# A change to a kernel

A Trainium2 kernel in Tile. Each change is traced through the code before it is run; then its result is given, and at the end why.

## The inputs

From the reference program:

~~~python
D_MODEL = 1024
BATCH = 1
SEQ = 1024
DEPTH = 2
MEM_LEN = 256
BRANCH_WIDTH = D_MODEL // 2
N_BRANCH = 3
DA_QK_DIM = 64
DA_V_DIM = 2 * DA_QK_DIM
DA_WIDTH = BRANCH_WIDTH
DA_HEADS = DA_WIDTH // DA_V_DIM
DA_QK_WIDTH = 2 * DA_HEADS * DA_QK_DIM
RW_HEAD = 64
RW_WIDTH = BRANCH_WIDTH
RW_HEADS = RW_WIDTH // RW_HEAD
RW_DECAY_LORA = 64
RW_AAA_LORA = 64
RW_SHIFT_WIDTH = 3 * RW_WIDTH + RW_DECAY_LORA + RW_AAA_LORA
MU_SPLITS = (RW_WIDTH, 2 * RW_WIDTH, 3 * RW_WIDTH, 3 * RW_WIDTH + RW_DECAY_LORA)
CA_HEADS = 4
CA_WIDTH = BRANCH_WIDTH
CA_HEAD_DIM = CA_WIDTH // CA_HEADS
ROPE_THETA = 500000.0
ROPE_FRAC = 4
Q_BLOCK = 128
NORM_EPS = 1e-6
GN_EPS = 64e-5
IN_SIZES = (
    DA_QK_WIDTH, DA_QK_WIDTH, DA_WIDTH, DA_WIDTH,
    RW_WIDTH, RW_WIDTH, RW_WIDTH, RW_DECAY_LORA, RW_AAA_LORA,
    RW_WIDTH,
    CA_WIDTH, CA_WIDTH,
    N_BRANCH * D_MODEL,
)
IN_WIDTH = sum(IN_SIZES)
IN_SPLITS = tuple(sum(IN_SIZES[:i + 1]) for i in range(len(IN_SIZES) - 1))
def setup_inputs(seed: int = 0) -> dict:
    key = jax.random.key(seed)
    ks = jax.random.split(key, 24)
    L = DEPTH
    n = lambda k, shape, s: s * jax.random.normal(k, shape, jnp.float32)
    return {
        'x': n(ks[0], (BATCH, SEQ, D_MODEL), 1.0),
        'mem': n(ks[1], (BATCH, MEM_LEN, D_MODEL), 1.0),
        'norm_g': 1.0 + n(ks[2], (L, D_MODEL), 0.05),
        'mem_norm_g': 1.0 + n(ks[3], (L, D_MODEL), 0.05),
        'w_in': n(ks[4], (L, D_MODEL, IN_WIDTH), D_MODEL ** -0.5),
        'w_mem_kv': n(ks[5], (L, D_MODEL, 2 * CA_WIDTH), D_MODEL ** -0.5),
        'da_q_norm': 1.0 + n(ks[6], (L, DA_QK_DIM), 0.05),
        'da_k_norm': 1.0 + n(ks[7], (L, DA_QK_DIM), 0.05),
        'da_lambda': n(ks[8], (L, 4, DA_QK_DIM), 0.1),
        'da_subln': 1.0 + n(ks[9], (L, DA_V_DIM), 0.05),
        'rw_mu': jax.random.uniform(ks[10], (L, RW_SHIFT_WIDTH), jnp.float32),
        'rw_w0': -3.0 + n(ks[11], (L, RW_WIDTH), 1.0),
        'rw_w_up': n(ks[12], (L, RW_DECAY_LORA, RW_WIDTH), 0.1),
        'rw_a0': n(ks[13], (L, RW_WIDTH), 0.1),
        'rw_a_up': n(ks[14], (L, RW_AAA_LORA, RW_WIDTH), RW_AAA_LORA ** -0.5),
        'rw_k_k': 0.85 + n(ks[15], (L, RW_WIDTH), 0.05),
        'rw_k_a': 1.0 + n(ks[16], (L, RW_WIDTH), 0.05),
        'rw_r_k': n(ks[17], (L, RW_HEADS, RW_HEAD), 0.1),
        'rw_ln_g': 1.0 + n(ks[18], (L, RW_WIDTH), 0.05),
        'rw_ln_b': n(ks[19], (L, RW_WIDTH), 0.02),
        'ca_q_norm': 1.0 + n(ks[20], (L, CA_HEAD_DIM), 0.05),
        'ca_k_norm': 1.0 + n(ks[21], (L, CA_HEAD_DIM), 0.05),
        'w_branch': n(ks[22], (L, N_BRANCH, BRANCH_WIDTH, D_MODEL), BRANCH_WIDTH ** -0.5),
        'w_out': n(ks[23], (L, D_MODEL, D_MODEL), D_MODEL ** -0.5),
    }
def setup_inputs(seed=0):
    import zlib
    import numpy as np
    out = dict(_drawn_inputs(seed))
    spreads = {}
    factors = {'mem_norm_g': 8.0,
     'da_q_norm': 3.146,
     'da_k_norm': 3.028,
     'da_lambda': 3.619,
     'da_subln': 3.262,
     'rw_a0': 3.156,
     'rw_k_k': 3.698,
     'rw_ln_b': 6.058,
     'ca_q_norm': 8.0,
     'ca_k_norm': 8.0}
    for name, (base, spread) in spreads.items():
        noise = np.random.default_rng([zlib.crc32(name.encode()), seed]).standard_normal(out[name].shape)
        drawn = base * np.exp(spread * noise) if base else spread * noise
        out[name] = __import__('jax').numpy.asarray(drawn.astype(out[name].dtype))
    for name, factor in factors.items():
        out[name] = (out[name] * factor).astype(out[name].dtype)
    return out
~~~

## The kernel

This version passes the check below. Parts that the changes do not touch are left out, as marked.

~~~python
import math
from contextlib import ExitStack
import numpy as np
import concourse.bass as bass
import concourse.tile as tile
from concourse import mybir
from concourse._compat import with_exitstack
F32 = mybir.dt.float32
F32R = mybir.dt.float32r
BF16 = mybir.dt.bfloat16
I32 = mybir.dt.int32
AF = mybir.ActivationFunctionType
ALU = mybir.AluOpType
AX = mybir.AxisListType
P = 128
S = 1024
D = 1024
DEPTH = 2
NK = D // P
M = 256
NT = S // P
C = 64
EPS = 1e-6
GN_EPS = 64e-5
EH = math.exp(-0.5)
NEG = -1e30
# ... lines 27 to 30 left out
_sizes = dict(g=8, mg=8, mu=13, w0=4, a0=4, kk=4, ka=4, rk=4, lg=4, lb=4,
              caq=1, cak=1, daq=1, dak=1, sub=1)
PC, _o = {}, 0
for _k, _n in _sizes.items():
    PC[_k] = (_o, _o + _n)
    _o += _n
NPAR = _o
# ... lines 38 to 40 left out
    CC[_k] = (_o, _o + _n)
    _o += _n
NCON = _o
def constants():
    c = np.zeros((P, NCON), np.float32)
    def part(name):
        return c[:, CC[name][0]:CC[name][1]]
# ... lines 48 to 64 stand in the diff
    ang = (np.arange(S, dtype=np.float32)[None, :] * inv[:, None]).astype(np.float32).astype(np.float64)
# ... lines 66 to 72 stand in the diff
    f = {k: np.asarray(v) for k, v in inp.items()}
    def tiles(w):
        k, c = w.shape[1:]
        return np.ascontiguousarray(w.reshape(L, k // P, P, c // P, P).transpose(0, 3, 2, 1, 4))
    def col(a, n):
        return a.reshape(L, n, P).transpose(0, 2, 1)
    def twice(a):
        return np.concatenate([a, a], axis=1)[:, :, None]
    lam = np.broadcast_to(f["da_lambda"].reshape(L, 1, 256), (L, P, 256))
    par = np.concatenate([
# ... lines 83 to 85 left out
        twice(f["da_q_norm"]), twice(f["da_k_norm"]), f["da_subln"][:, :, None]], axis=2)
    con, att = constants()
    wb = f["w_branch"].reshape(L, 3, 4, P, 4, 256).transpose(0, 1, 4, 3, 2, 5)
    return {
        "xT": np.ascontiguousarray(f["x"][0].T.reshape(NK, P, S)),
        "memT": np.ascontiguousarray(f["mem"][0].T.reshape(NK, P, M).transpose(1, 0, 2)),
        "par": np.ascontiguousarray(par),
        "lam": np.ascontiguousarray(lam),
        "lora": np.ascontiguousarray(np.concatenate([f["rw_w_up"], f["rw_a_up"]], axis=1)),
        "w_in": tiles(f["w_in"]),
        "w_mem": tiles(f["w_mem_kv"]),
        "w_branch": np.ascontiguousarray(wb),
        "w_out": tiles(f["w_out"]),
        "con": con,
        "att": att,
    }
@with_exitstack
def trunk(ctx, tc, io, out, layers=DEPTH, dump=None):
    nc = tc.nc
    PSUM, DRAM = bass.MemoryType.PSUM, bass.MemoryType.DRAM
    cp = ctx.enter_context(tc.tile_pool(name="cp", bufs=1))
    lp = ctx.enter_context(tc.tile_pool(name="lp", bufs=1))
    hp = ctx.enter_context(tc.tile_pool(name="hp", bufs=1))
    wp = ctx.enter_context(tc.tile_pool(name="wp", bufs=2))
    tp = ctx.enter_context(tc.tile_pool(name="tp", bufs=3))
    dp = ctx.enter_context(tc.tile_pool(name="dp", bufs=1, space=DRAM))
    pj = ctx.enter_context(tc.tile_pool(name="pj", bufs=2, space=PSUM))
    pa = ctx.enter_context(tc.tile_pool(name="pa", bufs=2, space=PSUM))
    pu = ctx.enter_context(tc.tile_pool(name="pu", bufs=1, space=PSUM))
    pg = ctx.enter_context(tc.tile_pool(name="pg", bufs=3, space=PSUM))
    con = cp.tile([P, NCON], F32, name="con")
    nc.sync.dma_start(con, io["con"])
    par = cp.tile([P, DEPTH, NPAR], F32, name="par")
# ... lines 119 to 122 left out
    ones = cp.tile([P, 1], F32, name="ones")
    nc.vector.memset(ones, 1.0)
    neh = cp.tile([P, 1], F32, name="neh")
    nc.vector.memset(neh, -0.5 * EH)
    def ttv(o, a, b, op, eng=None):
        (eng or nc.vector).tensor_tensor(o, a, b, op=op)
    def stt(o, a, s, b, op0, op1):
        nc.vector.scalar_tensor_tensor(o, a, s, b, op0=op0, op1=op1)
    def split(hi, lo, src, eng=None):
        nc.scalar.activation(hi, src, AF.Copy)
        ttv(lo, src, hi.bitcast(F32), ALU.subtract, eng)
    def rsqrt(o, ms, n, scale, eps, post=1.0, tag="rs"):
        v = tp.tile([P, 16], F32, name="rs_v", tag=tag + "_v")[:, :n]
        t = tp.tile([P, 16], F32, name="rs_t", tag=tag + "_t")[:, :n]
        i = tp.tile([P, 16], I32, name="rs_i", tag=tag + "_i")[:, :n]
        nc.vector.tensor_scalar(v, ms, scale, eps, op0=ALU.mult, op1=ALU.add)
        nc.vector.tensor_scalar(i, v.bitcast(I32), 1, None, op0=ALU.arith_shift_right)
        nc.vector.tensor_scalar(i, i, -1, 0x5F3759DF, op0=ALU.mult, op1=ALU.add)
        y = i.bitcast(F32)
        for k in range(3):
            ttv(t, y, y, ALU.mult)
            stt(t, t, -0.5, v, ALU.mult, ALU.mult)
            if k < 2:
                stt(y, t, 1.5, y, ALU.add, ALU.mult)
            else:
                stt(o, t, 1.5, y, ALU.add, ALU.mult)
        if post != 1.0:
            nc.vector.tensor_scalar(o, o, post, None, op0=ALU.mult)
    def weight(src, eng=None, wp=wp):
        raw = wp.tile([P, 8 * P], F32, name="w_raw", tag="w_raw")
        hi = wp.tile([P, 8 * P], F32R, name="w_hi", tag="w_hi")
        lo = wp.tile([P, 8 * P], F32R, name="w_lo", tag="w_lo")
        nc.sync.dma_start(raw, src.rearrange("p k c -> p (k c)"))
        with tc.high_priority():
            split(hi, lo, raw, eng or nc.gpsimd)
        return (hi.rearrange("p (k c) -> p k c", k=src.shape[1]),
                lo.rearrange("p (k c) -> p k c", k=src.shape[1]))
    def product(ps, w, act, nk, cols, toks):
# ... lines 161 to 167 stand in the diff
        return slice(h * 512, h * 512 + 512)
    def project(h, l, j, take, eng=None):
        w = weight(io["w_in"][l, j], eng)
        for hf in range(2):
            ps = pj.tile([P, 512], F32, name="ps_pj", tag="pj")
            product(ps, w, h, NK, slice(0, P), half(hf))
            with tc.high_priority():
                take(hf, ps)
    def transpose(o, i):
        nc.tensor.transpose(o, i, ident)
    def token_sums(ps, sq, n, rhs, first=True, last=True):
        c = rhs.shape[-1]
        for j in range(n):
            nc.tensor.matmul(ps[:, j * c:(j + 1) * c], sq[:, j * P:(j + 1) * P], rhs,
                             start=first and j == 0, stop=last, skip_group_check=True)
    def spread(ps, col, n, c):
        b = tp.tile([P, 512], F32, name="spread", tag="t512")
        bv = b[:, :n * P].rearrange("p (j c f) -> p j c f", j=n, c=c)
        nc.scalar.copy(bv, col.rearrange("p (j c) -> p j c", c=c).unsqueeze(3).to_broadcast([P, n, c, P // c]))
        for j in range(n):
            nc.tensor.matmul(ps[:, j * P:(j + 1) * P], b[:, j * P:(j + 1) * P], ident,
                             start=j == 0, stop=True, skip_group_check=True)
    def pcol(l, name, i=0):
# ... lines 191 to 196 stand in the diff
        rsqrt(r, ss[:, :4], 4, 1.0 / D, EPS)
        rb = pg.tile([P, 512], F32, name="ps_rb", tag="g")
        spread(rb, r, 4, 1)
        rbs = tp.tile([P, 512], F32, name="rbs", tag="t512")
        nc.scalar.copy(rbs, rb)
        for k in range(NK):
            t = tp.tile([P, 512], F32, name="h_t", tag="t512")
            stt(t, x1[:, k, :], pcol(l, "g", k), rbs, ALU.mult, ALU.mult)
            split(hh[:, k, half(hf)], hl[:, k, half(hf)], t, nc.gpsimd if k % 3 == 2 else nc.vector)
    def squares(ss, x, k):
        sq = tp.tile([P, 512], F32, name="sq", tag="t512")
        nc.scalar.activation(sq, x, AF.Square)
        token_sums(ss, sq, 4, ones, first=k == 0, last=k == NK - 1)
    def prepare(l):
        q = {}
        q["lora"] = lp.tile([P, 512], F32, name="lora", tag="lora")
        nc.sync.dma_start(q["lora"], io["lora"][l])
        m = lp.tile([P, 13 + 8 + 8 + 4 + 8 + 8], F32, name="misc", tag="misc")
        o = 0
        def take(n):
            nonlocal o
            o += n
            return m[:, o - n:o]
        def pc(name):
            return par[:, l, PC[name][0]:PC[name][1]]
        q["omu"] = take(13)
        nc.vector.tensor_scalar(q["omu"], pc("mu"), -1.0, 1.0, op0=ALU.mult, op1=ALU.add)
        q["hw0"], q["ha0"] = take(4), take(4)
        nc.vector.tensor_scalar(q["hw0"], pc("w0"), 0.5, None, op0=ALU.mult)
        nc.vector.tensor_scalar(q["ha0"], pc("a0"), 0.5, None, op0=ALU.mult)
        q["hka"], q["oka"] = take(4), take(4)
        nc.vector.tensor_scalar(q["hka"], pc("ka"), 0.5, None, op0=ALU.mult)
# ... lines 229 to 236 stand in the diff
        e2, nlam = take(2), take(1)
        lt = tp.tile([P, 512], F32, name="lam", tag="t512")
        nc.sync.dma_start(lt[:, :256], io["lam"][l])
        lv = lt[:, :256].rearrange("p (a b d) -> p a b d", a=2, b=2)
        pr = lt[:, 256:384].rearrange("p (a d) -> p a d", a=2)
        ttv(pr, lv[:, :, 0, :], lv[:, :, 1, :], ALU.mult)
        nc.vector.tensor_reduce(e2, pr, axis=AX.X, op=ALU.add)
        nc.scalar.activation(e2, e2, AF.Exp)
# ... lines 245 to 292 stand in the diff
            nc.scalar.activation(th, ps, AF.Tanh, scale=0.5)
            stt(th, th, 1.0, ps, ALU.add, ALU.mult)
            nc.gpsimd.dma_start(z_d[n, i][:, half(hf)], th)
        project(h, l, j, take)
    def shifted(l, q, mp, mi, hf, ps, carry, o):
        m = mp.tile([P, 513], F32, name="sh_m", bufs=2)
        if hf == 0:
            nc.gpsimd.memset(m[:, 0:1], 0.0)
        else:
            nc.scalar.copy(m[:, 0:1], carry)
        nc.scalar.activation(m[:, 1:513], ps, AF.Identity, scale=pcol(l, "mu", mi))
        if hf == 0:
            nc.scalar.copy(carry, m[:, 512:513])
        stt(o, ps, q["omu"][:, mi:mi + 1], m[:, 0:512], ALU.mult, ALU.add)
    def lora_inputs(l, q, h, mp):
        lw = mp.tile([P, S], F32, name="lw", bufs=1)
        carry = mp.tile([P, 1], F32, name="carry", bufs=4)
        def take(hf, ps):
            shifted(l, q, mp, 12, hf, ps, carry, lw[:, half(hf)])
            nc.scalar.activation(lw[0:64, half(hf)], lw[0:64, half(hf)], AF.Tanh)
        project(h, l, T_LORA, take)
        return lw
    def rwkv_prepare(l, q, h, ch, mp, lw, p):
# ... lines 316 to 318 left out
        for n, t in (("k", T_RWK), ("v", T_RWV), ("r", T_RWR)):
            x[n] = mp.tile([P, S], F32, name=f"sh_{n}", bufs=1)
            carry = mp.tile([P, 1], F32, name="carry", bufs=4)
            project(h, l, t + p, lambda hf, ps: shifted(l, q, mp, "rkv".index(n) * 4 + p, hf, ps, carry,
                                                        x[n][:, half(hf)]))
        for hf in range(2):
            r, k, v = (x[n][:, half(hf)] for n in "rkv")
            cols = slice(p * P, p * P + P)
            pw = pg.tile([P, 512], F32, name="ps_lo", tag="g")
            nc.tensor.matmul(pw, q["lora"][0:64, cols], lw[0:64, half(hf)], start=True, stop=True)
# ... lines 329 to 348 left out
            sq = mp.tile([P, 512], F32, name="r_sq", bufs=1)
            nc.scalar.activation(sq, k, AF.Square, scale=pcol(l, "kk", p))
            ss = pg.tile([P, 512], F32, name="ps_ss", tag="g")
# ... lines 352 to 355 left out
            rb = pg.tile([P, 512], F32, name="ps_rb", tag="g")
# ... lines 357 to 373 left out
            for c4 in range(2):
                for hd in range(2):
                    rows = slice(hd * 64, hd * 64 + 64)
# ... lines 377 to 395 left out
            nc.scalar.copy(vv[0:64, 0], pv[0:64])
            nc.scalar.copy(vv[0:64, 1], pv[64:128])
        return sc, ra, kn, vu, bv, dc
    def rwkv_run(l, q, mp, p, sc, ra, kn, vu, bv, dc):
        scv = sc.rearrange("p c h t -> p t (c h)")
        lt_t = mp.tile([P, 1024], F32, name="inv_l", bufs=1)
        xt = mp.tile([P, 1024], F32, name="inv_x", bufs=1)
        ut = mp.tile([P, 512], F32, name="inv_u", bufs=1)
# ... lines 404 to 411 left out
        for kx in range(31):
            n, w = 31 - kx, kx // 2 + 1
            u = ut[:, :n * w].rearrange("p (a b) -> p a b", b=w)
            ttv(u, lt[:, kx + 1:, kx:kx + 1].to_broadcast([P, n, w]),
                xe[:, kx:kx + 1, :w].to_broadcast([P, n, w]), ALU.mult)
            ttv(xe[:, kx + 1:, :w], xe[:, kx + 1:, :w], u, ALU.add)
# ... lines 418 to 421 left out
        hs = lt_t[96:128].rearrange("p (n j) -> p n j", j=32)
        ph = [pa.tile([P, 512], F32, name="ps_h", tag="a") for _ in range(2)]
# ... lines 424 to 427 left out
        for b in range(2):
            nc.scalar.copy(lt_t[96:128, half(b)], ph[b][96:128, :])
        nc.vector.transpose(scv[64:96, 64:96, :], xt[0:32])
        nc.vector.transpose(scv[96:128, 96:128, :], xt[32:64])
        ph = [pa.tile([P, 512], F32, name="ps_h", tag="a") for _ in range(2)]
        for n in range(32):
            nc.tensor.matmul(ph[n // 16][64:96, (n % 16) * 32:(n % 16) * 32 + 32], hs[:, n, :], scn[96:128, n, 96:128],
# ... lines 435 to 441 stand in the diff
        st = None
        for c in range(16):
            hf, ci = c // 8, c % 8
            v, r = vu[hf], ra[hf]
            a = pa.tile([P, 512], F32, name="ps_a", tag="a")
            for hd in range(2):
                hc = slice(hd * 64, hd * 64 + 64)
                nc.tensor.matmul(a[:, hc], sc[0:64, c, hd, :], v[0:64, ci, hc], start=hd == 0, stop=False,
                                 skip_group_check=True)
            if st is not None:
                nc.tensor.matmul(a[:, :P], r[:, ci, :], st, start=False, stop=False, skip_group_check=True)
            z = mp.tile([P, P], F32, name="cz", bufs=2)
            nc.vector.tensor_copy(z[64:128, :], a[64:128, :P])
            u = pu.tile([P, 512], F32, name="ps_u", tag="u")
            for hd in range(2):
                hc = slice(hd * 64, hd * 64 + 64)
                nc.tensor.matmul(u[64:128, hc], sc[64:128, c, hd, 64:128], z[64:128, hc], start=hd == 0, stop=True,
                                 skip_group_check=True)
            nc.vector.tensor_copy(v[64:128, ci, :], u[64:128, :P])
            if c < 15:
                for hd in range(2):
                    hc = slice(hd * 64, hd * 64 + 64)
                    nc.tensor.matmul(u[hc, P:P + 64], kn[hf][:, ci, hc], v[:, ci, hc], start=hd == 0, stop=True,
                                     skip_group_check=True)
                s2 = sts[c % 2]
                dcc = dc[hf][:, ci:ci + 1]
                if st is not None:
                    sd = mp.tile([P, P], F32, name="sd", bufs=1)
                    nc.vector.tensor_scalar(sd, st, dcc, None, op0=ALU.mult)
                for hd in range(2):
                    hc = slice(hd * 64, hd * 64 + 64)
                    if st is None:
                        nc.vector.tensor_scalar(s2[hc, hc], u[hc, P:P + 64], dcc[hc], None, op0=ALU.mult)
                    else:
                        stt(s2[hc, hc], u[hc, P:P + 64], dcc[hc], sd[hc, hc], ALU.mult, ALU.add)
                st = s2
            for hd in range(2):
                hc = slice(hd * 64, hd * 64 + 64)
                nc.tensor.matmul(a[0:64, hc], sc[64:128, c, hd, 0:64], v[64:128, ci, hc], start=False, stop=True,
# ... lines 481 to 493 stand in the diff
        nc.sync.dma_start(zs, z_d[1, p])
        for hf in range(2):
# ... lines 496 to 502 stand in the diff
            nc.gpsimd.dma_start(y_d[1, p][:, half(hf)], y)
    def cross_prepare(l, q, h, mp, i):
        qT = mp.tile([P, S], F32, name="cq", bufs=2)
        ss = pu.tile([P, 512], F32, name="ps_ss", tag="u")
        def take(hf, ps):
            sq = tp.tile([P, 512], F32, name="sq", tag="t512")
            nc.scalar.copy(qT[:, half(hf)], ps)
            nc.scalar.activation(sq, ps, AF.Square)
            token_sums(ss[:, hf * 4:], sq, 4, ones, first=hf == 0)
        project(h, l, T_CAQ + i, take)
        es = mp.tile([P, NT], F32, name="ces", bufs=2)
        rsqrt(es, ss[:, :NT], NT, 1.0 / P, EPS, post=P ** -0.5)
        return qT, es
    def cross_run(mp, kT, vm, i, qT, es):
        zs = mp.tile([P, S], F32, name="zs", bufs=1)
        nc.sync.dma_start(zs, z_d[2, i])
        pT = [mp.tile([P, S], F32, name="dwT", bufs=2) for _ in range(2)]
        for t2 in range(4):
            ps = pg.tile([P, 512], F32, name="ps_c", tag="g")
            for u in range(2):
                t = t2 * 2 + u
                nc.tensor.matmul(ps[:, u * M:u * M + M], qT[:, t * P:t * P + P], kT[:, i, :], start=True, stop=True)
# ... lines 525 to 527 left out
            nc.vector.tensor_reduce(mx, pv, axis=AX.X, op=ALU.max)
            stt(mx, mx, -1.0, es[:, t2 * 2:t2 * 2 + 2], ALU.mult, ALU.mult)
            e = mp.tile([P, 2, M], F32, name="ce", bufs=2)
            for u in range(2):
                t = t2 * 2 + u
                nc.scalar.activation(e[:, u, :], pv[:, u, :], AF.Exp, scale=es[:, t:t + 1], bias=mx[:, u:u + 1],
# ... lines 534 to 536 left out
                nc.vector.tensor_scalar(e[:, u, :], e[:, u, :], ls[:, u:u + 1], None, op0=ALU.mult)
            pt = pa.tile([P, 512], F32, name="ps_t", tag="a")
            for u in range(2):
                for m in range(2):
                    transpose(pt[:, (m * 2 + u) * P:(m * 2 + u + 1) * P], e[:, u, m * P:m * P + P])
            for m in range(2):
                nc.vector.tensor_copy(pT[m][:, t2 * 256:t2 * 256 + 256], pt[:, m * 256:m * 256 + 256])
        for hf in range(2):
# ... lines 545 to 559 stand in the diff
                nc.scalar.activation(g[:, half(hf)], ps, AF.Identity, scale=pcol(l, "da" + n))
                nc.scalar.activation(sq, ps, AF.Square)
                token_sums(ss[:, hf * 8:], sq, 4, hind, first=hf == 0)
            project(h, l, tl + i, take)
            if n == "q":
                rsqrt(es.rearrange("p t c -> p (t c)"), ss[:, :16], 16, 1.0 / 64, EPS, post=0.125)
            else:
                r = mp.tile([P, 16], F32, name="dkr", bufs=2)
                rsqrt(r, ss[:, :16], 16, 1.0 / 64, EPS)
                for hf in range(2):
# ... lines 570 to 584 stand in the diff
            nc.scalar.copy(vt, ps)
            pt = pu.tile([P, 512], F32, name="ps_t", tag="u")
            for j in range(4):
                transpose(pt[:, j * P:j * P + P], vt[:, j * P:j * P + P])
# ... lines 589 to 598 stand in the diff
            nk = (t + 1) * P
# ... lines 600 to 606 stand in the diff
                for b in range(nb):
# ... lines 608 to 615 stand in the diff
                    pss.append((ps, n))
# ... lines 617 to 623 stand in the diff
                if nb == 2:
                    ttv(ls[:, 0:1], ls[:, 0:1], ls[:, 1:2], ALU.add)
                ee.append(e)
                ll.append(ls)
            cf = mp.tile([P, 2], F32, name="dcf", bufs=2)
            nc.vector.reciprocal(cf[:, 0:1], ll[0][:, 0:1])
            nc.vector.reciprocal(cf[:, 1:2], ll[1][:, 0:1])
            stt(cf[:, 1:2], cf[:, 1:2], ll[0][:, 0:1], q["nlam"], ALU.mult, ALU.mult)
            stt(ee[0][:, :nk], ee[1][:, :nk], cf[:, 1:2], ee[0][:, :nk], ALU.mult, ALU.add)
            wT = mp.tile([P, NT, P], F32, name="dwT", bufs=2)
            for b in range(nb):
                n = min(4, t + 1 - b * 4)
                pt = pa.tile([P, 512], F32, name="ps_t", tag="a")
                for j in range(n):
                    transpose(pt[:, j * P:j * P + P], ee[0][:, (b * 4 + j) * P:(b * 4 + j + 1) * P])
                dst = wT[:, b * 4:b * 4 + n, :].rearrange("p t k -> p (t k)")
                if b == 0:
                    nc.scalar.copy(dst, pt[:, :n * P])
                else:
                    nc.vector.tensor_copy(dst, pt[:, :n * P])
            po = pa.tile([P, 512], F32, name="ps_o", tag="a")
            for j in range(t + 1):
                nc.tensor.matmul(po[:, :P], wT[:, j, :], v[:, j, :], start=j == 0, stop=j == t)
# ... lines 647 to 659 stand in the diff
        for ni, n in enumerate((1, 2, 0)):
            yh = [mp.tile([P, S], F32R, name="yh", bufs=4) for _ in range(4)]
            yl = [mp.tile([P, S], F32R, name="yl", bufs=4) for _ in range(4)]
            for i in range(4):
                yr = mp.tile([P, S], F32, name="yr", bufs=2)
                nc.sync.dma_start(yr, y_d[n, i])
                split(yh[i], yl[i], yr, nc.vector)
            for dd in range(4):
                wb = weight(io["w_branch"][l, n, dd], wp=mp)
                for d2 in range(2):
                    d = dd * 2 + d2
                    wg = weight(io["w_in"][l, T_GATE + n * 8 + d])
                    for hf in range(2):
                        ps = pj.tile([P, 512], F32, name="ps_pj", tag="pj")
                        product(ps, wg, h, NK, slice(0, P), half(hf))
                        tg = tp.tile([P, 512], F32, name="tg", tag="t512")
                        nc.scalar.activation(tg, ps, AF.Tanh, scale=0.5)
                        pb = pg.tile([P, 512], F32, name="ps_b", tag="g")
                        k3 = 0
                        for i in range(4):
                            for a, b in ((0, yh), (0, yl), (1, yh)):
                                nc.tensor.matmul(pb, wb[a][:, i, d2 * P:d2 * P + P], b[i][:, half(hf)],
                                                 start=k3 == 0, stop=k3 == 11)
                                k3 += 1
                        if ni == 0:
                            stt(mg[:, d, half(hf)], tg, 1.0, pb, ALU.add, ALU.mult)
                        else:
                            stt(tg, tg, 1.0, pb, ALU.add, ALU.mult)
# ... lines 688 to 698 stand in the diff
                w = weight(io["w_out"][l, d])
# ... lines 700 to 716 stand in the diff
            for k in range(NK):
# ... lines 718 to 723 stand in the diff
            with tc.tile_pool(name="rwp", bufs=1) as mp:
                lw = lora_inputs(l, q, h, mp)
                for p in range(4):
                    unit = rwkv_prepare(l, q, h, ch, mp, lw, p)
                    silu(h, l, T_RWZ + p, 1, p)
                    if p < 3:
                        rwkv_run(l, q, ch, p, *unit)
                        silu(h, l, T_CAZ + p, 2, p)
                        silu(h, l, T_DAZ + p, 0, p)
            rwkv_run(l, q, ch, 3, *unit)
# ... lines 734 to 740 stand in the diff
                        ahead = cross_prepare(l, q, h, mp, i + 1) if i < 3 else None
# ... lines 742 to 758 stand in the diff
            with tc.tile_pool(name="mep", bufs=1) as mp:
                merge(l, h, mp, mg)
            if dump is not None and l == layers - 1:
                dump(nc, y_d=y_d, z_d=z_d, mg=mg)
            hn = new_h() if l < layers - 1 else None
            with tc.tile_pool(name="oup", bufs=1) as mp:
                project_out(l, mp, mg, hn)
            h = hn
def kernel(**inputs):
# ... lines 768 to 770 left out
    arrays, io = {}, {}
    for name, a in layout(inputs).items():
        arrays[f"in_{name}_dram"] = a
        io[name] = nc.dram_tensor(f"in_{name}_dram", a.shape, F32, kind="ExternalInput").ap()
    out = nc.dram_tensor("out_0_dram", (NK, P, S), F32, kind="ExternalOutput").ap()
    with tile.TileContext(nc) as tc:
        trunk(tc, io, out)
    r = _run(nc, [arrays], core_ids=[0])
    return np.ascontiguousarray(r.results[0]["out_0_dram"].reshape(D, S).T)[None]
~~~

## The check

Each version is built for the chip and then run in the instruction-level simulator with its race detector on. The run must end, and the outputs must be finite and agree with the reference within bounds. A version can fail by a data race, a semaphore race, a deadlock, NaN or inf, wrong values, a read of memory that it has not written, or a refusal by the build. The simulator fills memory that was never written with NaN and refuses most reads of bytes that still belong to an earlier tile. Tile gives a tile its slot at its first write; tiles of one tag take their slots in the order in which the code first writes them, while other ready work may be reordered; a deadlock over slots is found when the kernel is built.

## Change 1, to the kernel above

~~~diff
--- before.py
+++ after.py
@@ -48,17 +48,12 @@
     part("ident")[:] = np.eye(P)
     blk = np.arange(P) // 64
     part("bones")[:] = blk[:, None] == blk[None, :]
-    att = np.zeros((P, 2 * S + 2 * P), np.float32)
-    perm = att[:, 2 * S:2 * S + P]
-    for b in (0, 64):
-        for d in range(8):
-            perm[b + d + 8, b + d] = -1.0
-            perm[b + d, b + d + 8] = 1.0
+    att = np.zeros((P, 2 * S + P), np.float32)
     s = np.arange(64)[:, None]
     t = np.arange(64)[None, :]
     m = np.concatenate([s <= t, s < t], axis=1)
     part("mask")[:] = np.concatenate([m, m], axis=0)
-    att[:, 2 * S + P:] = np.where(np.arange(P)[:, None] >= np.arange(P)[None, :], 0.0, NEG)
+    att[:, 2 * S:] = np.where(np.arange(P)[:, None] >= np.arange(P)[None, :], 0.0, NEG)
     part("hind")[:] = blk[:, None] == np.arange(2)[None, :]
     part("one").reshape(P, 8, 65)[:, :, 0] = 1.0
     inv = (np.float32(1.0) / (np.float32(500000.0) ** (np.arange(0, 16, 2, dtype=np.float32) / np.float32(16)))).astype(np.float32)
@@ -66,7 +61,7 @@
     att[:, :S] = 1.0
     for b in (0, 8, 64, 72):
         att[b:b + 8, :S] = np.cos(ang)
-        att[b:b + 8, S:2 * S] = np.sin(ang)
+        att[b:b + 8, S:2 * S] = np.sin(ang) if b % 64 else -np.sin(ang)
     return c, att
 def layout(inp):
     L = DEPTH
@@ -161,7 +156,7 @@
         n = 0
         for k in range(nk):
             for a, b in ((0, 0), (0, 1), (1, 0)):
-                nc.tensor.matmul(ps, w[a][:, k, cols], act[b][:, k, toks],
+                nc.tensor.matmul(ps, w[a][:, k, cols], act[b][k] if toks is None else act[b][:, k, toks],
                                  start=n == 0, stop=n == 3 * nk - 1)
                 n += 1
     def half(h):
@@ -191,6 +186,7 @@
         return par[:, l, PC[name][0] + i:PC[name][0] + i + 1]
     y_d = dp.tile([3, 4, P, S], F32, name="y_d")
     z_d = dp.tile([3, 4, P, S], F32, name="z_d")
+    kv_d = dp.tile([DEPTH, 8, P, M], F32, name="kv_d")
     x_d = dp.tile([NK, P, S], F32, name="x_d")
     def normed(l, hf, x1, ss, hh, hl):
         r = tp.tile([P, 4], F32, name="h_r", tag="h_r")
@@ -229,8 +225,6 @@
         nc.vector.tensor_scalar(q["oka"], pc("ka"), -0.5, 1.0, op0=ALU.mult, op1=ALU.add)
         q["nkk"] = take(4)
         nc.vector.tensor_scalar(q["nkk"], pc("kk"), -1.0, None, op0=ALU.mult)
-        q["gqk"] = take(1)
-        ttv(q["gqk"], pc("caq"), pc("cak"), ALU.mult)
         lam_init = 0.8 - 0.6 * math.exp(-0.3 * l)
         q["sub"] = take(1)
         nc.vector.tensor_scalar(q["sub"], pc("sub"), 1.0 - lam_init, None, op0=ALU.mult)
@@ -245,48 +239,50 @@
         stt(nlam, e2[:, 1:2], -lam_init, e2[:, 0:1], ALU.add, ALU.subtract)
         q["nlam"] = nlam
         return q
-    def memory(l, q, ap):
-        kT = ap.tile([P, 4, M], F32, name="kT", bufs=1)
-        vm = ap.tile([P, 4, 2, P], F32, name="vm", bufs=1)
-        with tc.tile_pool(name="mp", bufs=1) as mp:
-            mt = mp.tile([P, NK, M], F32, name="mt")
-            nc.sync.dma_start(mt, io["memT"])
-            ss = pg.tile([P, 512], F32, name="ps_ss", tag="g")
+    def memory(mp, gqk):
+        mt = mp.tile([P, NK, M], F32, name="mt")
+        nc.sync.dma_start(mt, io["memT"])
+        ss = pg.tile([P, 512], F32, name="ps_ss", tag="g")
+        for k in range(NK):
+            sq = tp.tile([P, 512], F32, name="sq", tag="t512")[:, :M]
+            nc.scalar.activation(sq, mt[:, k, :], AF.Square)
+            token_sums(ss, sq, 2, ones, first=k == 0, last=k == NK - 1)
+        r = tp.tile([P, 2], F32, name="m_r", tag="m_r")
+        rsqrt(r, ss[:, :2], 2, 1.0 / D, EPS)
+        rb = pg.tile([P, 512], F32, name="ps_rb", tag="g")
+        spread(rb, r, 2, 1)
+        rbs = mp.tile([P, M], F32, name="m_rb")
+        nc.scalar.copy(rbs, rb[:, :M])
+        for l in range(layers):
+            mh = mp.tile([P, NK, M], F32R, name="mh", bufs=2)
+            ml = mp.tile([P, NK, M], F32R, name="ml", bufs=2)
             for k in range(NK):
-                sq = tp.tile([P, 512], F32, name="sq", tag="t512")[:, :M]
-                nc.scalar.activation(sq, mt[:, k, :], AF.Square)
-                token_sums(ss, sq, 2, ones, first=k == 0, last=k == NK - 1)
-            r = tp.tile([P, 2], F32, name="m_r", tag="m_r")
-            rsqrt(r, ss[:, :2], 2, 1.0 / D, EPS)
-            rb = pg.tile([P, 512], F32, name="ps_rb", tag="g")
-            spread(rb, r, 2, 1)
-            mh = mp.tile([P, NK, M], F32R, name="mh")
-            ml = mp.tile([P, NK, M], F32R, name="ml")
-            for k in range(NK):
-                stt(mt[:, k, :], mt[:, k, :], pcol(l, "mg", k), rb[:, :M], ALU.mult, ALU.mult)
-                split(mh[:, k, :], ml[:, k, :], mt[:, k, :])
+                t = mp.tile([P, M], F32, name="m_t", bufs=2)
+                stt(t, mt[:, k, :], pcol(l, "mg", k), rbs, ALU.mult, ALU.mult)
+                split(mh[:, k, :], ml[:, k, :], t)
             for j in range(8):
                 w = weight(io["w_mem"][l, j])
                 ps = pj.tile([P, 512], F32, name="ps_pj", tag="pj")[:, :M]
                 product(ps, w, (mh, ml), NK, slice(0, P), slice(0, M))
-                kv = mp.tile([P, M], F32, name="kv", bufs=1)
+                kv = mp.tile([P, M], F32, name="kv", bufs=2)
                 nc.scalar.copy(kv, ps)
+                o = mp.tile([P, M], F32, name="kvo", bufs=2)
                 if j < 4:
-                    s2 = mp.tile([P, M], F32, name="ks", bufs=1)
+                    s2 = mp.tile([P, M], F32, name="ks", bufs=2)
                     nc.scalar.activation(s2, ps, AF.Square)
-                    ss = pg.tile([P, 512], F32, name="ps_ss", tag="g")
+                    ss = pa.tile([P, 512], F32, name="ps_ss", tag="a")
                     token_sums(ss, s2, 2, ones)
-                    r = tp.tile([P, 2], F32, name="m_r", tag="m_r")
-                    rsqrt(r, ss[:, :2], 2, 1.0 / P, EPS)
-                    rb = pg.tile([P, 512], F32, name="ps_rb", tag="g")
+                    r = mp.tile([P, 2], F32, name="k_r", bufs=2)
+                    rsqrt(r, ss[:, :2], 2, 1.0 / P, EPS, tag="kr")
+                    rb = pa.tile([P, 512], F32, name="ps_rb", tag="a")
                     spread(rb, r, 2, 1)
-                    stt(kT[:, j, :], kv, q["gqk"], rb[:, :M], ALU.mult, ALU.mult)
+                    stt(o, kv, gqk[:, l:l + 1], rb[:, :M], ALU.mult, ALU.mult)
                 else:
-                    pt = pg.tile([P, 512], F32, name="ps_t", tag="g")
+                    pt = pu.tile([P, 512], F32, name="ps_t", tag="u")
                     for t in range(2):
                         transpose(pt[:, t * P:(t + 1) * P], kv[:, t * P:(t + 1) * P])
-                    nc.vector.tensor_copy(vm[:, j - 4, :, :], pt[:, :M].rearrange("p (t d) -> p t d", t=2))
-        return kT, vm
+                    nc.vector.tensor_copy(o, pt[:, :M])
+                nc.gpsimd.dma_start(kv_d[l, j], o)
     def silu(h, l, j, n, i):
         def take(hf, ps):
             th = tp.tile([P, 512], F32, name="z_t", tag="t512")
@@ -435,7 +431,7 @@
                              start=True, stop=True)
         for b in range(2):
             nc.vector.tensor_copy(scn[64:96, b * 16:b * 16 + 16, 96:128], ph[b][64:96, :].rearrange("p (n t) -> p n t", t=32))
-        yn = mp.tile([P, 8, P], F32, name="yn", bufs=1)
+        yn = mp.tile([P, 8, P], F32, name="inv_x", bufs=1)
         sts = [mp.tile([P, P], F32, name="st", bufs=2) for _ in range(2)]
         for s2 in sts:
             nc.gpsimd.memset(s2, 0.0)
@@ -481,13 +477,14 @@
                                  skip_group_check=True)
             nc.scalar.copy(yn[(c % 2) * 64:(c % 2) * 64 + 64, c // 2, :], a[0:64, :P])
         yv = yn.rearrange("p t (h f) -> p (t h) f", h=2)
-        t1 = mp.tile([P, 1024], F32, name="inv_x", bufs=1)
         mean = mp.tile([P, 16], F32, name="gn_m", bufs=1)
         nc.vector.tensor_reduce(mean, yv, axis=AX.X, op=ALU.add)
         nc.vector.tensor_scalar(mean, mean, 1.0 / 64, None, op0=ALU.mult)
         ttv(yv, yv, mean.unsqueeze(2).to_broadcast([P, 16, 64]), ALU.subtract)
-        nc.scalar.activation(t1, yn.rearrange("p t f -> p (t f)"), AF.Square)
-        nc.vector.tensor_reduce(mean, t1.rearrange("p (n f) -> p n f", f=64), axis=AX.X, op=ALU.add)
+        for hf in range(2):
+            t1 = mp.tile([P, 512], F32, name="inv_u", bufs=1)
+            nc.scalar.activation(t1, yn[:, hf * 4:hf * 4 + 4, :].rearrange("p t f -> p (t f)"), AF.Square)
+            nc.vector.tensor_reduce(mean[:, hf * 8:hf * 8 + 8], t1.rearrange("p (n f) -> p n f", f=64), axis=AX.X, op=ALU.add)
         rsqrt(mean, mean, 16, 1.0 / 64, GN_EPS, tag="gn")
         ttv(yv, yv, mean.unsqueeze(2).to_broadcast([P, 16, 64]), ALU.mult)
         zs = mp.tile([P, S], F32, name="inv_l", bufs=1)
@@ -496,7 +493,7 @@
             ps = pa.tile([P, 512], F32, name="ps_y", tag="a")
             for j in range(4):
                 transpose(ps[:, j * P:(j + 1) * P], yn[:, hf * 4 + j, :])
-            y = mp.tile([P, 512], F32, name="y_o", bufs=1)
+            y = mp.tile([P, 512], F32, name="y_o", bufs=2)
             nc.scalar.activation(y, ps, AF.Identity, scale=pcol(l, "lg", p), bias=pcol(l, "lb", p))
             ttv(y, y, bv[hf], ALU.add, nc.gpsimd)
             ttv(y, y, zs[:, half(hf)], ALU.mult, nc.gpsimd)
@@ -545,15 +542,15 @@
             ps = pg.tile([P, 512], F32, name="ps_o", tag="g")
             for m in range(2):
                 nc.tensor.matmul(ps, vm[:, i, m, :], pT[m][:, half(hf)], start=m == 0, stop=m == 1)
-            y = tp.tile([P, 512], F32, name="y_o", tag="t512")
+            y = mp.tile([P, 512], F32, name="ce", bufs=2)
             ttv(y, ps, zs[:, half(hf)], ALU.mult)
             nc.gpsimd.dma_start(y_d[2, i][:, half(hf)], y)
     def diff_prepare(l, q, h, mp, rope, i):
-        cos, sin, perm, identb, negb = rope
+        cos, sin, rot = rope
         es = mp.tile([P, NT, 2], F32, name="des", bufs=2)
         qk = {}
         for n, tl in (("k", T_DAK), ("q", T_DAQ)):
-            g = mp.tile([P, S], F32, name="dg", bufs=1)
+            g = mp.tile([P, S], F32, name="d" + n, bufs=1)
             ss = pu.tile([P, 512], F32, name="ps_ss", tag="u")
             def take(hf, ps):
                 sq = tp.tile([P, 512], F32, name="sq", tag="t512")
@@ -570,15 +567,15 @@
                     rb = pu.tile([P, 512], F32, name="ps_rb", tag="u")
                     spread(rb, r[:, hf * 8:hf * 8 + 8], 4, 2)
                     ttv(g[:, half(hf)], g[:, half(hf)], rb, ALU.mult)
-            o = mp.tile([P, S], F32, name="d" + n, bufs=2)
+            for c in (0, 64):
+                nc.sync.dma_start(rot[n][c:c + 8, :], g[c + 8:c + 16, :])
+                nc.sync.dma_start(rot[n][c + 8:c + 16, :], g[c:c + 8, :])
             for hf in range(2):
-                pr = pu.tile([P, 512], F32, name="ps_pr", tag="u")
-                nc.tensor.matmul(pr, perm, g[:, half(hf)], start=True, stop=True)
                 sn = mp.tile([P, 512], F32, name="dsn", bufs=3)
-                ttv(sn, pr, sin[:, half(hf)], ALU.mult)
-                ttv(o[:, half(hf)], g[:, half(hf)], cos[:, half(hf)], ALU.mult, nc.gpsimd)
-                ttv(o[:, half(hf)], o[:, half(hf)], sn, ALU.add, nc.gpsimd)
-            qk[n] = o
+                ttv(sn, rot[n][:, half(hf)], sin[:, half(hf)], ALU.mult, nc.gpsimd)
+                ttv(g[:, half(hf)], g[:, half(hf)], cos[:, half(hf)], ALU.mult)
+                ttv(g[:, half(hf)], g[:, half(hf)], sn, ALU.add)
+            qk[n] = g
         v = mp.tile([P, NT, P], F32, name="dv", bufs=2)
         def take_v(hf, ps):
             vt = mp.tile([P, 512], F32, name="dsn", bufs=3)
@@ -589,10 +586,22 @@
             nc.scalar.copy(v[:, hf * 4:hf * 4 + 4, :].rearrange("p t d -> p (t d)"), pt)
         project(h, l, T_DAV + i, take_v)
         return qk, v, es
-    def diff_run(l, q, mp, rope, i, qk, v, es):
-        cos, sin, perm, identb, negb = rope
-        zs = mp.tile([P, S], F32, name="zs", bufs=2)
+    def diff_run(l, q, mp, identb, negb, i, qk, v, es):
+        zs = mp.tile([P, S], F32, name="zs", bufs=1)
         nc.sync.dma_start(zs, z_d[0, i])
+        qs = [mp.tile([P, S], F32R, name="dqs", bufs=2) for _ in range(2)]
+        kh = [mp.tile([P, S], F32R, name="dkh", bufs=2) for _ in range(2)]
+        kl = mp.tile([P, S], F32R, name="dkl", bufs=1)
+        rows = (slice(0, 64), slice(64, 128))
+        for hf in range(2):
+            hs = half(hf)
+            for c in range(2):
+                a, b = rows[c], rows[1 - c]
+                nc.scalar.activation(qs[c][a, hs], qk["q"][a, hs], AF.Copy)
+                ttv(qs[c][b, hs], qk["q"][a, hs], qs[c][a, hs].bitcast(F32), ALU.subtract)
+                nc.scalar.activation(kh[c][a, hs], qk["k"][a, hs], AF.Copy)
+                nc.sync.dma_start(kh[c][b, hs], kh[c][a, hs])
+                ttv(kl[a, hs], qk["k"][a, hs], kh[c][a, hs].bitcast(F32), ALU.subtract)
         ov = mp.tile([P, NT, P], F32, name="dov", bufs=1)
         oss = mp.tile([P, NT], F32, name="doss", bufs=2)
         for t in range(NT):
@@ -600,7 +609,6 @@
             nb = 1 if nk <= 512 else 2
             ee, ll = [], []
             for c in range(2):
-                rows = slice(c * 64, c * 64 + 64)
                 mx = mp.tile([P, 2], F32, name="dmx", bufs=4)
                 ls = mp.tile([P, 2], F32, name="dls", bufs=4)
                 pss = []
@@ -608,8 +616,11 @@
                     n = min(512, nk - b * 512)
                     ps = pg.tile([P, 512], F32, name="ps_d", tag="g")
                     last = b == nb - 1
-                    nc.tensor.matmul(ps[:, :n], qk["q"][rows, t * P:t * P + P], qk["k"][rows, b * 512:b * 512 + n],
-                                     start=True, stop=not last, skip_group_check=True)
+                    tok, key = slice(t * P, t * P + P), slice(b * 512, b * 512 + n)
+                    nc.tensor.matmul(ps[:, :n], qs[c][:, tok], kh[c][:, key], start=True, stop=False,
+                                     skip_group_check=True)
+                    nc.tensor.matmul(ps[:, :n], qs[c][rows[c], tok], kl[rows[c], key], start=False, stop=not last,
+                                     skip_group_check=True)
                     if last:
                         nc.tensor.matmul(ps[:, n - P:n], identb, negb, start=False, stop=True, skip_group_check=True)
                     nc.vector.tensor_reduce(mx[:, b:b + 1], ps[:, :n], axis=AX.X, op=ALU.max)
@@ -617,7 +628,7 @@
                 if nb == 2:
                     ttv(mx[:, 0:1], mx[:, 0:1], mx[:, 1:2], ALU.max)
                 stt(mx[:, 0:1], mx[:, 0:1], -1.0, es[:, t, c:c + 1], ALU.mult, ALU.mult)
-                e = mp.tile([P, S], F32, name="de", bufs=3)
+                e = mp.tile([P, S], F32, name="de", bufs=4)
                 for b, (ps, n) in enumerate(pss):
                     nc.scalar.activation(e[:, b * 512:b * 512 + n], ps[:, :n], AF.Exp, scale=es[:, t, c:c + 1],
                                          bias=mx[:, 0:1], accum_out=ls[:, b:b + 1])
@@ -647,13 +658,13 @@
             nc.scalar.activation(ov[:, t, :], po[:, :P], AF.Identity, scale=cf[:, 0:1])
             jk = mp.tile([P, P], F32, name="djk", bufs=2)
             nc.scalar.activation(jk, ov[:, t, :], AF.Square, accum_out=oss[:, t:t + 1])
-        rsqrt(oss, oss, NT, 1.0 / P, EPS)
+        rsqrt(oss, oss, NT, 1.0 / P, EPS, tag="ds")
         ttv(ov, ov, oss.unsqueeze(2).to_broadcast([P, NT, P]), ALU.mult)
         for hf in range(2):
             pt = pa.tile([P, 512], F32, name="ps_t", tag="a")
             for j in range(4):
                 transpose(pt[:, j * P:j * P + P], ov[:, hf * 4 + j, :])
-            y = tp.tile([P, 512], F32, name="y_o", tag="t512")
+            y = mp.tile([P, 512], F32, name="dy", bufs=2)
             stt(y, pt, q["sub"], zs[:, half(hf)], ALU.mult, ALU.mult)
             nc.gpsimd.dma_start(y_d[0, i][:, half(hf)], y)
     def merge(l, h, mp, mg):
@@ -688,11 +699,14 @@
                             ttv(mg[:, d, half(hf)], mg[:, d, half(hf)], tg, ALU.add)
     def project_out(l, mp, mg, hnext):
         last = l == layers - 1
+        def parts(hf):
+            mh = [mp.tile([P, 512], F32R, name="mh", bufs=9) for _ in range(NK)]
+            ml = [mp.tile([P, 512], F32R, name="ml", bufs=9) for _ in range(NK)]
+            for k in range(NK):
+                split(mh[k], ml[k], mg[:, k, half(hf)], nc.vector)
+            return mh, ml
+        m = parts(0)
         for hf in range(2):
-            mh = mp.tile([P, NK, 512], F32R, name="mh", bufs=1)
-            ml = mp.tile([P, NK, 512], F32R, name="ml", bufs=1)
-            for k in range(NK):
-                split(mh[:, k, :], ml[:, k, :], mg[:, k, half(hf)], nc.vector)
             x1 = mp.tile([P, NK, 512], F32, name="x1", bufs=1)
             ss = pg.tile([P, 512], F32, name="ps_ss", tag="g")
             for d in range(NK):
@@ -700,17 +714,21 @@
                 xo = mp.tile([P, 512], F32, name="xo", bufs=3)
                 nc.sync.dma_start(xo, (io["xT"] if l == 0 else x_d)[d][:, half(hf)])
                 ps = pj.tile([P, 512], F32, name="ps_pj", tag="pj")
-                product(ps, w, (mh, ml), NK, slice(0, P), slice(0, 512))
+                product(ps, w, m, NK, slice(0, P), None)
                 stt(x1[:, d, :], ps, 0.25, xo, ALU.mult, ALU.add)
                 nc.gpsimd.dma_start((out if last else x_d)[d][:, half(hf)], x1[:, d, :])
                 if not last:
                     squares(ss, x1[:, d, :], d)
+            if hf == 0:
+                m = parts(1)
             if not last:
                 normed(l + 1, hf, x1, ss, *hnext)
     def new_h():
         return (hp.tile([P, NK, S], F32R, name="hh", tag="hh"), hp.tile([P, NK, S], F32R, name="hl", tag="hl"))
     h = new_h()
-    with tc.tile_pool(name="x0", bufs=2) as mp:
+    gqk = cp.tile([P, DEPTH], F32, name="gqk")
+    ttv(gqk, par[:, :, PC["caq"][0]], par[:, :, PC["cak"][0]], ALU.mult)
+    with tc.tile_pool(name="mem", bufs=1) as mm, tc.tile_pool(name="x0", bufs=2) as mp:
         for hf in range(2):
             x1 = mp.tile([P, NK, 512], F32, name="x1")
             ss = pg.tile([P, 512], F32, name="ps_ss", tag="g")
@@ -718,6 +736,7 @@
                 nc.sync.dma_start(x1[:, k, :], io["xT"][k][:, half(hf)])
                 squares(ss, x1[:, k, :], k)
             normed(0, hf, x1, ss, *h)
+        memory(mm, gqk)
     for l in range(layers):
         q = prepare(l)
         with tc.tile_pool(name="ch", bufs=1) as ch:
@@ -734,7 +753,10 @@
             silu(h, l, T_CAZ + 3, 2, 3)
             silu(h, l, T_DAZ + 3, 0, 3)
             with tc.tile_pool(name="kvp", bufs=1) as kp:
-                kT, vm = memory(l, q, kp)
+                kT = kp.tile([P, 4, M], F32, name="kT")
+                vm = kp.tile([P, 4, 2, P], F32, name="vm")
+                nc.sync.dma_start(kT, kv_d[l, 0:4].rearrange("j p m -> p j m"))
+                nc.sync.dma_start(vm.rearrange("p j t d -> p j (t d)"), kv_d[l, 4:8].rearrange("j p m -> p j m"))
                 with tc.tile_pool(name="cap", bufs=2) as mp:
                     unit = cross_prepare(l, q, h, mp, 0)
                     for i in range(4):
@@ -742,17 +764,22 @@
                         cross_run(mp, kT, vm, i, *unit)
                         unit = ahead
         with tc.tile_pool(name="atp", bufs=2) as mp:
-            att = mp.tile([P, 2 * S + 2 * P], F32, name="att", bufs=1)
-            nc.sync.dma_start(att, io["att"])
+            att = mp.tile([P, 2 * S], F32, name="att", bufs=1)
+            nc.sync.dma_start(att, io["att"][:, :2 * S])
+            neg = tp.tile([P, 512], F32, name="neg", tag="t512")[:, :P]
+            nc.sync.dma_start(neg, io["att"][:, 2 * S:])
             identb = mp.tile([P, P], BF16, name="identb", bufs=1)
             negb = mp.tile([P, P], BF16, name="negb", bufs=1)
             nc.scalar.copy(identb, ident)
-            nc.scalar.copy(negb, att[:, 2 * S + P:])
-            rope = (att[:, :S], att[:, S:2 * S], att[:, 2 * S:2 * S + P], identb, negb)
+            nc.scalar.copy(negb, neg)
+            rot = {n: mp.tile([P, S], F32, name="rot_" + n, bufs=1) for n in "kq"}
+            for n in "kq":
+                nc.gpsimd.memset(rot[n], 0.0)
+            rope = (att[:, :S], att[:, S:], rot)
             unit = diff_prepare(l, q, h, mp, rope, 0)
             for i in range(4):
                 ahead = diff_prepare(l, q, h, mp, rope, i + 1) if i < 3 else None
-                diff_run(l, q, mp, rope, i, *unit)
+                diff_run(l, q, mp, identb, negb, i, *unit)
                 unit = ahead
         with tc.tile_pool(name="mgp", bufs=1) as mp1:
             mg = mp1.tile([P, NK, S], F32, name="mg")
~~~

### Trace

1. Hunks in order.
 - `constants`: `perm` is gone, `att` shrinks to 2S+P columns, and some sine rows change sign.
 - `product`: `toks is None` picks `act[b][k]`.
 - New DRAM tile `kv_d` [2, 8, P, M].
 - `prepare`: `gqk` is removed.
 - `memory(mp, gqk)`: runs for both layers up front, uses PSUM tags `g`, `a`, `u`, `pj`, and stores to `kv_d`.
 - `rwkv_run`: `yn` takes tag `inv_x`, `t1` takes `inv_u` in halves, and `y_o` gets two slots.
 - `cross_run`: `y` takes tag `ce`.
 - `diff_prepare`: tags `dk`/`dq` have one slot, and rotation goes by DMA into `rot`.
 - `diff_run`: float32r tiles `dqs`, `dkh`, `dkl`, three products, `de` with four slots, rsqrt tag `ds`, and `dy`.
 - `project_out`: nine-slot `mh`/`ml` made by `parts`.
 - Top level: `gqk`, the `mem` pool, `kT`/`vm` loads, `neg`, and `rot`.

2. Sine signs. The old `perm` gave out[b+d] = -g[b+d+8] and out[b+d+8] = g[b+d] for b = 0, 64. The new copies put g[c+8:c+16] at rows c..c+7 and g[c:c+8] at c+8..c+15. `np.sin(ang) if b % 64 else -np.sin(ang)` negates b = 0 and 64 and keeps 8 and 72. The products agree. On the other rows sine is 0, and `nc.gpsimd.memset(rot[n], 0.0)` makes `rot` a finite 0. The mask at `att[:, 2 * S:]` is P wide, which matches `neg`.

3. `memory`. `mt` is [P, 8, 256] and is no longer overwritten, since `t` takes the scaled value, so layer 1 still sees raw memory. `rbs` is copied out of PSUM before the layer loop. For j < 4, `ss` and `rb` take the two `a` slots; rsqrt has read `ss` before the next trip needs its slot. For j ≥ 4 the transposes fill `pt[:, 0:256]`, all of what is copied. Every `o` is fully written before `nc.gpsimd.dma_start(kv_d[l, j], o)`. Is `gqk[:, l:l + 1]` filled first? `ttv(gqk, ...)` precedes the call, and `par` is [P, DEPTH, NPAR], so the slice is [P, 2]. The later loads of `kv_d[l, 0:4]` and `kv_d[l, 4:8]` read blocks j = 0..7, all stored, and the framework orders them as it does `y_d`.

4. `rwkv_run`. The printed last reads of `xt` are the two `nc.vector.transpose` calls, before `yn` is first written at c = 0. `ut` and `t1` are both [P, 512]. `t1` of half 0 covers t = 0..3, eight groups of 64, into `mean[:, 0:8]`; half 1 fills 8..15. The old mean has been consumed by the subtract. Lines 418 to 427 are partly left out, but `xt` is read in print after them.

5. One slot for `dk`/`dq` while `diff_prepare(i + 1)` stands before `diff_run(i)`: is there a slot cycle? The new `dk` (i = 1) is first written by the ScalarE activation in `take`, and waits for the readers of `dk` (i = 0), the splits at the head of `diff_run(0)`. Those splits need `dqs`, `dkh`, `dkl`, none used by `diff_prepare`. The blocked prepare holds `pj` slots, weights and perhaps `u`; `diff_run` takes only `g` and `a` in PSUM, and `dy` and tag `ds` have replaced `t512` and `rs`. A middle trip (i = 2) has its splits wait for `diff_run(1)` to free `dqs`, which again uses nothing of the blocked prepare. At i = 3 nothing is ahead. No cycle appears, because ready work may overtake.

6. In-place rotation. `nc.sync.dma_start(rot[n][c:c + 8, :], g[c + 8:c + 16, :])` reads `g` before the cosine multiply overwrites it, and the next unit rewrites `rot[n]` after the GpSimd multiply has read it. Both are tracked write-after-read pairs. `g` and `rot` are F32 on both sides, so these copies are plain.

7. Space in the attention pool, in bytes: `att` 8192, `identb` and `negb` 512, `rot` 8192, `dk`+`dq` 8192, `dsn` 6144, `dv` 8192, `zs` 4096, `dqs` 8192, `dkh` 8192, `dkl` 4096, `dov` 4096, `de` 16384, `dwT` 8192, `djk` 1024, `dy` 4096, small tiles about 640. That is about 98400. Outside, `hp` is 65536, `wp` 24576, and the constants, layer tiles and `tp` about 15200. The total is near 203700 of about 212800, some 9 KiB spare.

8. The product algebra. `qs[c]` holds the high part on rows a and the low part on rows b; `kh[c]` holds the high part on both. The full contraction gives qhi·khi + qlo·khi, and the second matmul adds qhi·klo on rows[c]. Flags: `start=True` on the first only, and the mask matmul ends the group. The values would be right. The subtract has both inputs on rows a, one quadrant, so the mixed-quadrant refusal does not apply.

9. How do rows b of `kh[c]` get written? `nc.sync.dma_start(kh[c][b, hs], kh[c][a, hs])`, with `kh = [mp.tile([P, S], F32R, name="dkh", bufs=2) ...]`. Source and destination are both float32r, which looks like equal types. The Trainium skill's DMA bandwidth and descriptors page says otherwise: a float32r source is read as float32, so a float32r destination always counts as a cast, casting in a DMA belongs to the GpSimd queue alone, and this is enforced at build time. The issuer here is `nc.sync`, a hardware-descriptor queue. No `bitcast(F32)` stands on either operand, unlike the subtract beside it. The first trip, i = 0, hf = 0, c = 0, already issues it: 64 rows by 512 columns.

10. Does any printed passing line do likewise? The `weight` DMA fills `raw`, an F32 tile, and only engines write `hi` and `lo`; `yr` and `xo` are F32 too. No printed DMA of the earlier version has a float32r destination, so nothing there contradicts step 9.

11. `project_out`. `parts(0)` takes eight of nine slots. `parts(1)` is written after the d loop; its first tile takes slot nine and the rest wait for matmuls of half 0. Those matmuls need nothing of `parts(1)`. `act[b][k]` is a [P, 512] tile, the width of `ps`. In `cross_run`, `y` [P, 512] under `ce` matches [P, 2, 256].

12. Weighing. The arithmetic, slots and space come out sound. The one fault is the Sync-queue copy into a float32r tile, met while the kernel is being built, before any schedule or value matters. The forecast is that the builder rejects that DMA as a cast on a queue that cannot cast.

Verdict before the run: the build refuses it (chance of passing: 5 in 100).

### Result

The version was refused by the build.

~~~text
ValueError: only gpsimd can initiate dmas that cast (dtypes that differ, or float32r to float32r), but attempted to cast in_=AP(tensor=Tile(name='dkh_7032', shape=VecI64([128, 1024]), dtype=dt.float32r, base_partition=0, manual_sbuf_range=None, manual_base_name=None, donated_from=None), offset=0, ap=[[1024, 64], [1, 512]], const_val=None, runtime_checks=(), dep_tracking_offset=None) to out=AP(tensor=Tile(name='dkh_7032', shape=VecI64([128, 1024]), dtype=dt.float32r, base_partition=0, manual_sbuf_range=None, manual_base_name=None, donated_from=None), offset=65536, ap=[[1024, 64], [1, 512]], const_val=None, runtime_checks=(), dep_tracking_offset=None)
  line 804, in kernel: trunk(tc, io, out)
  line 782, in trunk: diff_run(l, q, mp, identb, negb, i, *unit)
  line 603, in diff_run: nc.sync.dma_start(kh[c][b, hs], kh[c][a, hs])
~~~

## Trying a fix

Step 9 found this. The message names `dkh_7032` as both operands: `[1024, 64], [1, 512]` is its 64 rows by 512 columns, and `offset=65536` is row 64, the start of rows b when c = 0. An engine must write those rows.

~~~diff
--- before.py
+++ after.py
@@ -601,5 +601,5 @@
                 ttv(qs[c][b, hs], qk["q"][a, hs], qs[c][a, hs].bitcast(F32), ALU.subtract)
                 nc.scalar.activation(kh[c][a, hs], qk["k"][a, hs], AF.Copy)
-                nc.sync.dma_start(kh[c][b, hs], kh[c][a, hs])
+                nc.scalar.activation(kh[c][b, hs], qk["k"][a, hs], AF.Copy)
                 ttv(kl[a, hs], qk["k"][a, hs], kh[c][a, hs].bitcast(F32), ALU.subtract)
         ov = mp.tile([P, NT, P], F32, name="dov", bufs=1)
~~~

The refused DMA is gone. ScalarE rounds the same key rows into the other half, so both halves hold the same high part; `nc.scalar.copy(vv[0:64, 1], pv[64:128])` already shifts 64 rows. No tile or byte is added, and the extra read of `dk` sits beside the existing splits, so no slot cycle appears. The remaining risk is a second fault hidden until now, in the one-slot tags or the float32r group with its bfloat16 mask. Chance of passing: 84 in 100.

The patched version passed the check.

The pass confirms that the refused DMA was the fault and that writing rows b by ScalarE is accepted with right values; the patched version was not run on a chip. The patch cures the fault and keeps the 128-row product, giving up only the copy by DMA for one more activation per half and `c`. The cause's "An engine must write those rows" is too strong: by the message, a DMA started by gpsimd is allowed too.

## Why change 1 failed

The rule that decides the case is a build rule on the issuing queue: a DMA that casts may be started by gpsimd alone, and equal declared types are no protection where both are float32r. It comes from the Trainium skill's DMA page, and the message repeats it. Before the change, engines wrote the printed F32R tiles and the printed DMAs filled F32 tiles, so the rule was never met there.

On a chip. The build refuses this version, so no program exists and nothing reaches a chip.

The trace in hindsight. The forecast was right. Step 9 decided it, and step 10 held. Step 8 is false where it says "the mask matmul ends the group". That holds only for the last block. With nb = 2 and b = 0, the `kl` matmul ends it, because `stop=not last` is True there. Step 8 also calls rows a "one quadrant": their 64 rows cover two, and what matters is that both inputs of the subtract start in the same one. The listed items of step 7 recount to 98432 bytes, as stated, though its figure for constants rests partly on left-out lines. Step 4 also leans on lines that are partly left out. The patched version's pass settles the doubts about `dk`/`dq` slots, space, rotation signs and the nine-slot `mh`/`ml`, as far as the check tests them.

To carry over. When a change adds a DMA whose two dtypes differ or are both float32r, check the issuing engine: either counts as a cast, and only gpsimd may start it.
